# A change to a kernel

A Trainium2 kernel in raw Bass. Each change is traced through the code before it is run; then its result is given, and at the end why.

## The inputs

From the reference program:

~~~python
D_MODEL = 1024
BATCH = 1
SEQ = 1024
DEPTH = 1
DEC_BATCH = 8
DEC_SEQ = 8
PAST_LEN = 8192
PAGE_SIZE = 128
D_MIX = D_MODEL
POOL_WIDTH = D_MIX // 2
POOL_WINDOWS = (2, 4, 8, 16)
N_POOL_GROUPS = len(POOL_WINDOWS)
POOL_GROUP = POOL_WIDTH // N_POOL_GROUPS
POOL_BUF = max(POOL_WINDOWS) - 1
GLA_WIDTH = D_MIX - POOL_WIDTH
GLA_HEADS = 4
GLA_HEAD_V = GLA_WIDTH // GLA_HEADS
GLA_HEAD_K = GLA_HEAD_V // 2
GLA_KEY = GLA_HEADS * GLA_HEAD_K
GLA_GATE_RANK = 16
GLA_GATE_NORM = 16.0
GLA_CHUNK = 64
IN_SIZES = (POOL_WIDTH, GLA_KEY, GLA_KEY, GLA_WIDTH, GLA_GATE_RANK, GLA_WIDTH)
D_IN = sum(IN_SIZES)
D_FF = 2816
N_ADA = 9
EPS = 1e-6
kernel_name = "hymba_pool_gla_macaron_adaln_step"
_drawn_inputs = setup_inputs
def setup_inputs(seed: int = 0) -> dict:
    key = jax.random.key(seed)
    ks = jax.random.split(key, 24)
    def nrm(k, shape, scale=1.0):
        return jax.random.normal(k, shape, jnp.float32) * scale
    return {
        "x_prompt": nrm(ks[0], (BATCH, SEQ, D_MODEL)),
        "x_sample": nrm(ks[1], (DEC_BATCH, DEC_SEQ, D_MODEL)),
        "state_pool": nrm(ks[2], (DEPTH, DEC_BATCH, POOL_BUF, POOL_WIDTH)),
        "state_gla": nrm(ks[3], (DEPTH, DEC_BATCH, GLA_HEADS, GLA_HEAD_K, GLA_HEAD_V), 0.5),
        "c_prompt": nrm(ks[4], (BATCH, D_MODEL)),
        "c_sample": nrm(ks[5], (DEC_BATCH, D_MODEL)),
        "ln_ffn1": 1.0 + nrm(ks[6], (DEPTH, D_MODEL), 0.05),
        "ln_mix": 1.0 + nrm(ks[7], (DEPTH, D_MODEL), 0.05),
        "ln_ffn2": 1.0 + nrm(ks[8], (DEPTH, D_MODEL), 0.05),
        "w_ada": nrm(ks[9], (DEPTH, D_MODEL, N_ADA * D_MODEL), 0.5 * D_MODEL ** -0.5),
        "b_ada": nrm(ks[10], (DEPTH, N_ADA * D_MODEL), 0.01),
        "w_ffn1_up": nrm(ks[11], (DEPTH, D_MODEL, 2 * D_FF), D_MODEL ** -0.5),
        "w_ffn1_down": nrm(ks[12], (DEPTH, D_FF, D_MODEL), D_FF ** -0.5),
        "w_in": nrm(ks[13], (DEPTH, D_MODEL, D_IN), D_MODEL ** -0.5),
        "w_gk2": nrm(ks[14], (DEPTH, GLA_GATE_RANK, GLA_KEY), GLA_GATE_RANK ** -0.5),
        "b_gk2": nrm(ks[15], (DEPTH, GLA_KEY), 0.1),
        "w_pool": nrm(ks[16], (DEPTH, N_POOL_GROUPS, POOL_GROUP, POOL_GROUP), POOL_GROUP ** -0.5),
        "pool_scale": 1.0 + nrm(ks[17], (DEPTH, POOL_WIDTH), 0.1),
        "gla_norm": 1.0 + nrm(ks[18], (DEPTH, GLA_HEAD_V), 0.05),
        "w_out": nrm(ks[19], (DEPTH, D_MIX, D_MODEL), D_MIX ** -0.5),
        "w_ffn2_up": nrm(ks[20], (DEPTH, D_MODEL, 2 * D_FF), D_MODEL ** -0.5),
        "w_ffn2_down": nrm(ks[21], (DEPTH, D_FF, D_MODEL), D_FF ** -0.5),
        "ln_final": 1.0 + nrm(ks[22], (D_MODEL,), 0.05),
    }
def setup_inputs(seed=0):
    import zlib
    import numpy as np
    out = dict(_drawn_inputs(seed))
    spreads = {}
    factors = {'ln_ffn1': 5.772, 'ln_ffn2': 8.0, 'pool_scale': 9.245, 'gla_norm': 25.813}
    for name, (base, spread) in spreads.items():
        noise = np.random.default_rng([zlib.crc32(name.encode()), seed]).standard_normal(out[name].shape)
        drawn = base * np.exp(spread * noise) if base else spread * noise
        out[name] = __import__('jax').numpy.asarray(drawn.astype(out[name].dtype))
    for name, factor in factors.items():
        out[name] = (out[name] * factor).astype(out[name].dtype)
    return out
~~~

## The kernel

This version passes the check below. Parts that the changes do not touch are left out, as marked.

~~~python
from contextlib import ExitStack
import numpy as np
import concourse.bass as bass
from concourse import mybir
F32 = mybir.dt.float32
F32R = mybir.dt.float32r
U32 = mybir.dt.uint32
ALU = mybir.AluOpType
ACT = mybir.ActivationFunctionType
AXIS = mybir.AxisListType
P = 128
D = 1024
KT = D // P
SEQ = 1024
NSEQ, TSEQ = 8, 8
NS = NSEQ * TSEQ
TOK = SEQ + NS
F = 2816
FB = 2
NB = F // (FB * P)
CH0 = (0, 384, 768)
CHN = (384, 384, 320)
NC = 3
CMAX = 384
LASTP = CHN[2] - NS
HEADS, DK, DV = 4, 64, 128
GC = 64
PW = (2, 4, 8, 16)
HALO = 15
EW = HALO + LASTP + NSEQ * (HALO + TSEQ)
SB = HALO + LASTP
SW = HALO + TSEQ
EPS = 1e-6
NADA = 9
# ... lines 35 to 38 left out
PROJ = ([("glr", 0, V_GLR)] + [("k", j, V_K + P * j) for j in range(2)] + [("q", j, V_Q + P * j) for j in range(2)]
# ... lines 40 to 50 left out
_w = [[("p", _c, 3), ("p", _c, 4)] + [("w", _c - 1, _k) for _k in range(7)] for _c in range(NC)]
_p = [("p", 0, _u) for _u in range(10)]
NORMS = {3: (_p[:4], _p[5], _p[6:]), 4: (_w[1][:4], _w[1][4], _w[1][5:]), 5: (_w[2][:4], _w[2][4], _w[2][5:]),
# ... lines 54 to 56 left out
IDX = {(kind, j): i for i, (kind, j, _) in enumerate(PROJ)}
RING = 3
NMW = 3
NX = 9
PAIRS = (3, 3, 2)
HB = 272
HALF = 2 * HB
NF = F // P
Q_MIX, Q_F2 = 2, 5
NCOL = [(0, HALF), (HALF, HALF)] + [(CH0[_c], CHN[_c]) for _c in range(NC)] + [(0, HB), (HB, HB), (HALF, HALF)]
# ... lines 67 to 72 left out
KB = NF // 2
FH = KB * P
# ... lines 75 to 77 left out
DOWN = ((X21, (1, 0), ((0, 0),)),
# ... lines 79 to 84 left out
NSUB = 2 * len(DOWN)
NPT = NSUB * KB
NSTEP = NPT // 2
NXT = len(DOWN) * KB
NRES = 2 * NSUB
RES_HALF0 = 2 * 10
XRING = 16
DRING = 6
X_PLACE_FREE = (0, 0, 1, 1, 2, 2, 3, 3, 5, 5, 4, 4, 6, 6, 5, 5)
X_LEAD = 6
X_AT = [[2 * _s, 2 * _s + 1] if _s < X_LEAD else [_s + X_LEAD] if _s + X_LEAD < NXT else [] for _s in range(NSTEP)]
# ... lines 96 to 111 stand in the diff
for _u in range(1, len(ADA_AT)):
# ... lines 113 to 119 stand in the diff
NYST = 5
R_BADA, R_LN1, R_LNM, R_LN2, R_BGK, R_PS, R_GN, R_END = 0, 72, 80, 88, 96, 98, 102, 103
C_ID, C_SEQ, C_END = 0, 128, 136
C_RM, C_RATIO, C_CM, C_SM, CM_END = 0, 448, 508, 572, 636
def constants():
# ... lines 125 to 128 left out
    m[:, C_RM + CMAX:C_RM + CMAX + NS] = (np.arange(NS) % TSEQ != 0)
    for g, w in enumerate(PW):
# ... lines 131 to 133 left out
    m[:, C_SM:C_SM + GC] = (s <= t) & (s // TSEQ == t // TSEQ)
    c[:, C_SEQ:C_SEQ + NSEQ] = s // TSEQ == np.arange(NSEQ)[None]
    return c
class Steps:
# ... lines 138 to 149 left out
    def put(self, ins):
        self.n += 1
        ins.then_inc(self.sem, 1)
    def sync(self):
        self.eng.wait_ge(self.sem, self.n)
# ... lines 155 to 166 left out
def program(nc, i, o):
# ... lines 168 to 172 left out
    with es:
        xT = sb("xT", [P, KT, TOK])
# ... lines 175 to 177 left out
        ada = sb("ada", [P, NADA * KT, 9])
# ... lines 179 to 182 left out
        with ExitStack() as up:
            xo = sb("xo", [P, 2 * NPR, 2, 4, HB], F32R, up)
# ... lines 185 to 188 left out
            post = sb("post", [P, 2, 2, HB], F32, up)
            pp = sb("pp", [P, 3, 2, HB], F32, up)
            post1 = sb("post1", [P, 2, 2, HB], F32, up)
            xt = sb("xt", [P, 4, 2, HB], F32, up)
# ... lines 193 to 227 left out
        with ExitStack() as mix:
            E = sb("E", [P, 4, EW], F32, mix)
# ... lines 230 to 237 left out
            S = sb("S", [P, 3, 2, DV], F32, mix)
# ... lines 239 to 267 left out
        ps = [PS[:, b, :] for b in range(8)]
# ... lines 269 to 282 left out
        d_m = sem("down_step_done"); s_xacc = sem("residual")
# ... lines 284 to 310 left out
        def seqs(ap):
            return ap.rearrange("p (s t) -> p s t", t=TSEQ)
# ... lines 313 to 353 left out
        def half_combine(eng, half, n):
# ... lines 355 to 365 left out
            eng.tensor_tensor(y[:, out], y[:, a], y[:, b], ALU.add if n == 2 else ALU.subtract).then_inc(s_T, 1)
        def down_raw(s):
            return ws[:, (s % DRING) // 2, 512 * (s % 2):512 * (s % 2 + 1)]
        def down_slot(s):
            return (s + 1) % 4
# ... lines 371 to 391 left out
        def final_at(which, s):
            return FINAL_AT.get(s) if which == 1 else None
        def final_bank(t, a):
            return ps[FINAL_BANK[t] + a]
        def cols(w, c0):
            return w[:, c0:c0 + P].rearrange("(k p) n -> p k n", p=P)
# ... lines 398 to 402 left out
        def _(sp):
            sp.dma_start(cst[:, :], i["const"][:, 0:C_END]).then_inc(s_cst, 16)
            for t in range(NX):
# ... lines 406 to 438 left out
            def store_weights(blk, f):
                dst = wsum[:, :, bass.ds(blk[0] + KB * f, 1), :].rearrange("o p t n -> p o (t n)")
# ... lines 441 to 447 left out
            def visits(which, b):
# ... lines 449 to 452 left out
                for f in range(FB):
                    if first and which == 1:
                        sp.wait_ge(m_wsp, NU)
                        if f == 1:
                            sp.wait_ge(g_s0, NSEQ)
# ... lines 458 to 461 left out
                    elif first and f == 1:
                        sp.dma_start(o["pool_s"][0, :, 0:HALO - TSEQ, :], i["state_pool"][0, :, TSEQ:HALO, :]).then_inc(s_cp, 16)
# ... lines 464 to 472 left out
                    if f == 1 or not first:
                        store_act(blk, f)
                    if first and f == 0:
                        sp.wait_ge(s_ys, 2 * (which + 1))
# ... lines 477 to 487 stand in the diff
                        src = down[FH * kind[0] + P * k:FH * kind[0] + P * (k + 1), 512 * kind[1] + 256 * m:512 * kind[1] + 256 * (m + 1)]
                    sp.dma_start(raw[:, 256 * a:256 * (a + 1)], src).then_inc(d_w[s % DRING], 16)
            def load_part(which, n):
                j, k = divmod(n, KB)
                part = DOWN[j][0]
                if n < DRING:
                    sp.wait_ge(s_m, NPR * 2 * NB * (which + 1) - 5)
                else:
                    sp.wait_ge(d_alo, NXT * which + n - DRING + 1)
                blocks = KB * which + k + 1
                if part < XT1:
                    sp.wait_ge(h_st[STORED[part]], 16 * blocks)
                elif part == XT4 and k < KB - 1:
                    sp.wait_ge(h_st[STORED[part]], 32 * blocks + 16)
                else:
                    sp.wait_ge(h_st[STORED[part]], 32 * KB * (which + 1))
                sp.dma_start(araw[:, n % DRING, :], hidden[part, P * k:P * (k + 1), :]).then_inc(d_a[n % DRING], 16)
            def ada_piece(u, kk):
                sp.dma_start(down_ada(u)[:, kk, :], ada_unit(AU_FIRST + u)[:, kk, :]).then_inc(s_aD[u % 2], 16)
            def down_loads(which):
# ... lines 508 to 512 left out
                for n in range(DRING):
# ... lines 514 to 518 left out
                    for kk in range(KT):
                        ada_piece(0, kk)
                for n in range(DRING, X_EARLY):
                    load_part(which, n)
                for s in range(4, DRING):
# ... lines 524 to 530 stand in the diff
                        load_part(which, n)
                    if s == 13:
                        store_later_sums(blk)
                    for piece in ADA_PIECES[s] if which == 0 else ():
                        u, kk = divmod(piece, KT)
# ... lines 536 to 540 left out
                    if which == 1 and s == 24:
                        sp.wait_ge(s_m, NPR * 4 * NB)
                        sp.dma_start(lnf[:, :], i["ln_final"].rearrange("(a d) -> a d", a=1).broadcast_to([P, D])).then_inc(s_lnf, 16)
# ... lines 544 to 551 left out
            for g, (kind, c, u) in enumerate(UNITS):
                if g == NU - 3:
# ... lines 554 to 556 left out
                    sp.dma_start(o["pool_s"][0, :, HALO - TSEQ:HALO, :], rows[NS:2 * NS, :]).then_inc(m_ust, 16)
# ... lines 558 to 561 left out
                if g < NMW:
                    sp.wait_ge(d_wlo, (74, 76, NSTEP)[g])
# ... lines 564 to 567 left out
                if g == NMW - 1:
                    sp.wait_ge(d_m, NPT)
                    sp.wait_ge(s_xacc, NRES)
                    sp.dma_start(cmx[:, :], i["const"][:, C_END:C_END + CM_END]).then_inc(m_ld, 16)
                    sp.dma_start(wg[:, :], i["w_gk2"]).then_inc(m_ld, 16)
                if g == 9:
                    sp.dma_start(wp[:, :, :], i["w_pool"].rearrange("g p n -> p g n")).then_inc(m_ld2, 16)
                    sp.dma_start(rows[0:NSEQ * HALO, :], i["state_pool"].rearrange("a b r d -> (a b r) d")).then_inc(m_ld2, 16)
                    for j in range(2):
                        sp.dma_start(S0[:, j, :, :], i["state_gla"][0, :, 2 * j:2 * j + 2, :, :]
# ... lines 578 to 584 stand in the diff
            sp.wait_ge(m_ust, 32)
            sp.wait_ge(m_st, 64)
            sp.wait_ge(s_cp, 16)
        @block.tensor
        def _(pe):
            def split_product(out, w_hi, w_lo, x_hi_, x_lo_, depth, x_ready=None):
                for k in range(depth):
                    if x_ready is not None:
                        pe.wait_ge(n_lo, x_ready + k + 1)
                    for a, (l, r) in enumerate(((w_hi, x_hi_), (w_hi, x_lo_), (w_lo, x_hi_))):
                        mm = pe.matmul(out, l(k), r(k), start=(k == 0 and a == 0), stop=(k == depth - 1 and a == 2))
                return mm
            def ada_rows(bank, k, w):
                q = k % 4
                return pe.matmul(bank[32 * q:32 * q + 32, :], csT[:, k, :], w, start=(k < 4), stop=(k >= 4))
            def ada_select(bank, sums):
                for a in range(4):
                    mm = pe.transpose(bank[:, P * a:P * (a + 1)], sums[:, P * a:P * (a + 1)], ident)
                mm.then_inc(s_asel, 1)
# ... lines 604 to 608 left out
            def row_factors(half):
                pe.wait_ge(r_dg, half + 1)
                for h in range(2):
                    at = HALF * half + HB * h
                    for t in range(at // P, -(-(at + HB) // P)):
                        w, c0, c1 = P if t < 8 else NS, max(at, P * t), min(at + HB, P * (t + 1))
                        mm = pe.matmul(norm_bank(half)[:, h, c0 - at:c1 - at], ones[0:w, :], diag[0:w, t, c0 - P * t:c1 - P * t],
                                       start=True, stop=True)
                mm.then_inc(n_ss, 1)
            def square_sums(k0, k1):
                half, bank = 3, norm_bank(Q_F2 + 2)
                for k in range(k0, k1):
                    pe.wait_ge(f_sq, k + 1)
                    for t in range(2):
                        mm = pe.matmul(bank[:, t, :], ones[:, :], y_tile(half, k)[:, t], start=(k == 0), stop=(k == KT - 1))
                    if k == KT - 1:
                        mm.then_inc(n_ss, 1)
            def up(which, blk, f, j, first, halves=(0, 1)):
# ... lines 627 to 635 left out
                if first and which == 1 and j < 4:
                    pe.wait_ge(m_x, KT * NC - (j == 0))
                    if j == 1:
                        pe.wait_ge(g_s0, NSEQ)
# ... lines 640 to 644 left out
                if first:
                    for h in halves:
                        pe.wait_ge(x_lo[h], NPR * which + SPLIT_AT[j] + 1)
                for k in range(4):
                    for a, (w, x) in enumerate(((woh, 0), (woh, 1), (wol, 0))):
                        for h in halves:
                            mm = pe.matmul(pair(j)[:, h, :], w[:, s, P * k:P * (k + 1)], x_operand(h, j, x)[:, k, :],
                                           start=(k == 0 and a == 0), stop=(k == 3 and a == 2))
                if 1 in halves:
                    mm.then_inc(s_m, 1)
# ... lines 655 to 664 left out
            def down_start(which, q):
                if q < 2:
                    pe.wait_ge(s_c, NPR * 2 * NB * (which + 1) - 1 + q)
                else:
                    pe.wait_ge(s_xacc, NRES * which + 2 * (q - 1))
                if which == 0 and q:
                    pe.wait_ge(s_ada, AU_FIRST + ADA_IN[q])
                if which == 0 and q == 13:
                    pe.wait_ge(n_v, Q_MIX + 1)
# ... lines 674 to 693 stand in the diff
                    u = ada_step(which, s)
                    if u is not None:
                        pe.wait_ge(s_aD[u % 2], 16 * KT * (u // 2 + 1))
                        if ADA_SUB[u]:
                            pe.wait_ge(s_xacc, 2 * ADA_SUB[u] - 1 + ADA_HIGH[u])
# ... lines 699 to 706 left out
                        pe.wait_ge(s_aevc, AU_FIRST + u + 1)
                        ada_select(ada_banks(u)[1], aev1)
                    if which == 0 and s == ONES_AT:
                        pe.wait_ge(s_xacc, 24)
# ... lines 711 to 717 stand in the diff
                for k in range(KT):
                    mm = pe.transpose(final_bank(t, k // 4)[0:w, P * (k % 4):P * (k % 4 + 1)], xT[:, k, P * t:P * t + w], ident)
                mm.then_inc(s_ft, 1)
            pe.wait_ge(s_cst, 16)
            for t in range(NX):
                pe.wait_ge(s_x[t], 16)
                n = P if t < 8 else NS
                for a in range(2):
                    bank = 2 + (2 * t + a) % 4
                    if 2 * t + a >= 4:
                        pe.wait_ge(s_trev, 2 * t + a - 3)
                    for k in range(4):
                        mm = pe.transpose(ps[bank][:, n * k:n * k + n], x_rows(t)[0:n, P * (4 * a + k):P * (4 * a + k + 1)],
                                          cst[0:n, C_ID:C_ID + n])
                    mm.then_inc(s_tr, 1)
            pe.wait_ge(s_small, 16 * 9)
            pe.transpose(ps[0][:, 0:R_END], vin[:, :], cst[0:R_END, C_ID:C_ID + R_END]).then_inc(s_tr, 1)
            for k in range(KT):
                mm = pe.transpose(ps[1][:, 9 * k:9 * k + 9], cin[:, P * k:P * (k + 1)], cst[0:9, C_ID:C_ID + 9])
            mm.then_inc(s_tr, 1)
            pe.wait_ge(s_ones, 2)
            pe.wait_ge(s_trev, 2 * NX)
# ... lines 740 to 757 left out
            def unit(g):
                kind, c, u = UNITS[g]
                pe.wait_ge(m_wsp, g + 1)
                if g == 0:
                    pe.wait_ge(s_xacc, NRES - 2)
# ... lines 763 to 772 left out
            def turn_v(c, h):
# ... lines 774 to 779 left out
                for t in range(PAIRS[c] + (c == 2)):
                    w = NS if c == 2 and t == 2 else P
                    mm = pe.transpose(ps[5 + h % 2][0:w, P * t:P * (t + 1)], vtmp[:, P * t:P * t + w], ident)
                mm.then_inc(m_vt, 1)
            def keys_scores(c, p):
# ... lines 785 to 793 left out
                for h in range(HEADS):
                    r = slice(DK * (h % 2), DK * (h % 2) + DK)
                    for a in range(w // GC):
                        cc = slice(P * p + GC * a, P * p + GC * (a + 1))
                        mm = pe.matmul(ps[3 + h % 2][GC * a:GC * (a + 1), GC * (h // 2):GC * (h // 2 + 1)],
                                       ks[r, h // 2, cc], qs[r, h // 2, cc], start=True, stop=True)
                mm.then_inc(g_at, 1)
            def update(c, p):
# ... lines 802 to 804 left out
                for a in range(2):
                    for h in range(HEADS):
                        mm = pe.matmul(ps[3 + a][DK * (h % 2):DK * (h % 2) + DK, P * (1 + h // 2):P * (2 + h // 2)],
                                       kdT[GC * a:GC * (a + 1), DK * h:DK * (h + 1)],
                                       vs[GC * a:GC * (a + 1), p, DV * h:DV * (h + 1)], start=True, stop=True)
                    mm.then_inc(g_u, 1)
            def output(c, p):
# ... lines 812 to 824 left out
                for h2 in range(2):
# ... lines 826 to 828 left out
                    if t < 8:
                        for a in range(2):
                            for h in pair:
                                r = slice(DK * (h % 2), DK * (h % 2) + DK)
                                mm = pe.matmul(ob(h)[:, GC * a:GC * (a + 1)], S[r, (2 * t + a) % 3, h2, :],
                                               qs[r, h2, P * p + GC * a:P * p + GC * (a + 1)], start=False, stop=(a == 1))
                    else:
                        for s in range(NSEQ):
                            for h in pair:
                                r = slice(DK * (h % 2), DK * (h % 2) + DK)
                                mm = pe.matmul(ob(h)[:, TSEQ * s:TSEQ * (s + 1)], S0[r, h2, s, :],
                                               qs[r, h2, P * p + TSEQ * s:P * p + TSEQ * (s + 1)], start=False, stop=(s == NSEQ - 1))
                mm.then_inc(g_o, 1)
# ... lines 842 to 851 left out
            def after(c, g):
# ... lines 853 to 864 left out
                mm = pe.matmul(ps[3 + g % 2][:, 0:np_], wp[:, g, :], E[:, g, HALO:HALO + np_], start=True, stop=True)
                if c == 2:
                    mm = pe.matmul(ps[3 + g % 2][:, np_:n], wp[:, g, :], sample_u(g), start=True, stop=True)
                mm.then_inc(m_z, 1)
                if c == 2 and g == 2:
# ... lines 870 to 873 left out
                    for k in range(4):
                        mm = pe.transpose(ps[5][0:HALO, P * k:P * (k + 1)], halo[:, k, :], ident)
                    mm.then_inc(m_ut, 1)
                    for k in range(4):
                        mm = pe.transpose(ps[6][0:NS, P * k:P * (k + 1)], vtmp[:, NS * k:NS * (k + 1)], ident)
                    mm.then_inc(m_ut, 1)
            def sample_update(s):
# ... lines 881 to 885 left out
                for h in range(HEADS):
                    mm = pe.matmul(ps[3 + s % 2][DK * (h % 2):DK * (h % 2) + DK, P * (h // 2):P * (h // 2 + 1)],
# ... lines 888 to 890 left out
            for g, (kind, c, u) in enumerate(UNITS):
# ... lines 892 to 925 left out
                if c == 2 and u == 11:
                    pe.wait_ge(n_v, 7)
                    for k in range(4):
                        mm = pe.transpose(ps[7][:, 120 * k:120 * (k + 1)], rows[0:120, P * k:P * (k + 1)],
# ... lines 930 to 944 left out
            for t in range(FINAL_TAIL, NX):
                pe.wait_ge(s_xacc, 2 * NRES)
# ... lines 947 to 950 left out
        def _(act):
# ... lines 952 to 982 left out
            def half_square(half, k):
                act.activation(y_tile(half, k), parts(xT[:, k, HALF * (half % 2):HALF * (half % 2 + 1)]), ACT.Square).then_inc(f_sq, 1)
            def half_shift(half, k0, k1):
                for k in range(k0, k1):
                    act.wait_ge(y_k[half % 2], scaled_at(half) + k + 1)
                    sh, gain = ada[:, 6 * KT * (half // 2) + k, 0:1], coef[:, 2 * (half // 2), k, 0:1]
                    y = y_tile(half, k)
                    act.activation(y, y, ACT.Identity, bias=sh, scale=gain).then_inc(y_sh[half % 2], 1)
            def part_shift(q, k0, k1):
                t = q - Q_F2
                for k in range(k0, k1):
                    act.wait_ge(y_k[0], KT + KT * t + k + 1)
                    y = y_tile(2, k)[:, t]
                    act.activation(y, y, ACT.Identity, bias=ada[:, 6 * KT + k, 0:1]).then_inc(y_sh[0], 1)
            def norm_squares(q, k_from=0, k_to=KT):
                c0, n = NCOL[q]
                for k in range(k_from, k_to):
# ... lines 1000 to 1003 left out
                    act.activation(square(q, k)[:, 0:n], xT[:, k, c0:c0 + n], ACT.Square).then_inc(n_sq, 1)
# ... lines 1005 to 1015 left out
            def norm_high(q, k_from, k_to):
# ... lines 1017 to 1022 left out
                sh = ada[:, 3 * KT:4 * KT, :]
# ... lines 1024 to 1036 left out
            def visits(which, b):
                blk = (b, NB * which)
                for f in range(FB):
                    first = isinstance(b, int) and b == 0 and f == 0
                    last = isinstance(b, int) and b == NB - 1 and f == 1
# ... lines 1042 to 1054 left out
                    if not last:
# ... lines 1056 to 1061 left out
                    if not last:
                        w_high(*next_visit(blk, f), 1)
            def part_high(which, n):
                act.wait_ge(d_a[n % DRING], 16 * ring_count(which, n, NXT))
                if n < XRING:
                    act.wait_ge(s_m, NPR * 2 * NB * (which + 1) - 6 + X_PLACE_FREE[n])
                else:
                    j, k = divmod(n - XRING, KB)
                    act.wait_ge(d_m, NPT * which + 2 * KB * j + KB + k + 1)
                act.activation(xr[:, x_slot(n), 0, :], araw[:, n % DRING, :], ACT.Copy).then_inc(d_ahi, 1)
            def down_high(which, s):
                act.wait_ge(d_w[s % DRING], 32 * ring_count(which, s, NSTEP))
                if s >= 4:
                    act.wait_ge(d_m, NPT * which + 2 * (s - 3))
                else:
# ... lines 1077 to 1083 stand in the diff
                    if s:
                        down_high(which, s)
                    if which == 0 and SQ_AT <= s < SQ_AT + KT:
                        if s == SQ_AT:
                            act.wait_ge(s_xacc, RES_HALF0)
# ... lines 1089 to 1102 left out
            for t in range(NX):
# ... lines 1104 to 1107 left out
                step.put(act.activation((pp, post)[t % 2].rearrange("p a b n -> p (a b n)")[0:w, 0:D], x_rows(t)[0:w, :], ACT.Square,
                                        accum_out=row_stat(0, t, t + 1)[0:w, :]))
            step.sync()
            for lo, hi in ((0, 5), (5, NX)):
                act.activation(row_stat(1, lo, hi), row_stat(0, lo, hi), ACT.Sqrt, scale=1.0 / D, bias=EPS).then_inc(n_ln, 1)
            act.wait_ge(s_tr, 2 * NX + 2)
# ... lines 1114 to 1137 left out
            act.wait_ge(d_m, NPT - 4)
            mix_hi(0)
            act.wait_ge(d_m, NPT)
# ... lines 1141 to 1171 left out
            for g, (kind, c, u) in enumerate(UNITS):
# ... lines 1173 to 1192 left out
                if kind == "p":
                    name, j, _ = PROJ[u]
                    bank = ps[g % RING]
                    if name == "glr":
                        if c:
                            act.wait_ge(m_vt, 4 * c)
                        act.activation(glr[0:16, 0:n], bank[0:16, 0:n], ACT.Copy).then_inc(m_ev, 1)
                    elif name == "k":
                        act.activation(ks[:, j, 0:n], bank[:, 0:n], ACT.Copy).then_inc(m_ev, 1)
                    elif name == "q":
                        act.activation(qs[:, j, 0:n], bank[:, 0:n], ACT.Copy).then_inc(m_ev, 1)
                    elif name == "v":
# ... lines 1205 to 1208 left out
                        act.activation(vtmp[:, 0:n], bank[:, 0:n], ACT.Copy).then_inc(m_ev, 1)
# ... lines 1210 to 1219 left out
                    else:
                        if c:
                            act.wait_ge(g_lo, c)
                        act.activation(og[:, j, 0:n], bank[:, 0:n], ACT.Silu).then_inc(m_ev, 1)
# ... lines 1224 to 1278 left out
        def _(gp):
# ... lines 1280 to 1350 left out
            for c in range(NC):
# ... lines 1352 to 1357 left out
                for g in range(4):
# ... lines 1359 to 1365 left out
                    for k in range(g + 1):
# ... lines 1367 to 1369 left out
                        ins = gp.tensor_tensor(dst[:, lo:W], src[:, lo:W], src[:, lo - (1 << k):W - (1 << k)], ALU.add)
                        if k < g or c == 0:
                            step(ins)
                    if c == 0:
                        ins = gp.tensor_tensor(dst[:, HALO:2 * HALO], dst[:, HALO:2 * HALO],
# ... lines 1375 to 1381 left out
        def _(dve):
# ... lines 1383 to 1400 left out
            def combine(blk, f, n):
# ... lines 1402 to 1414 left out
                dve.tensor_tensor(out, kept, pair((1, 2, 3, 4, 4, 5, 6)[n]), ALU.add).then_inc(s_c, 1)
# ... lines 1416 to 1428 left out
            def half_scale(half, k0, k1):
# ... lines 1430 to 1434 left out
                for k in range(k0, k1):
                    dve.tensor_tensor(y_tile(half, k), parts(xT[:, k, HALF * h:HALF * (h + 1)]), R, ALU.mult).then_inc(y_k[h], 1)
# ... lines 1437 to 1441 left out
            def norm(q, part):
# ... lines 1443 to 1454 left out
                def scaled(k):
                    yb = tb(3 + k % 2)
                    ins = dve.scalar_tensor_tensor(out=yb[:, 0:m], in0=xT[:, k, CH0[c]:CH0[c] + m], scalar=co[:, k, 0:1],
                                                   in1=R[:, 0:m], op0=ALU.mult, op1=ALU.mult)
                    if c == 2:
# ... lines 1460 to 1462 left out
                        ins = dve.tensor_tensor(seqs(yb[:, m:n]), seqs(yb[:, m:n]),
# ... lines 1464 to 1475 left out
                ins = dve.scalar_tensor_tensor(out=hl[c][:, k, 0:m], in0=yb[:, 0:m], scalar=sh[:, k, 0:1],
                                               in1=hh[c][:, k, 0:m].bitcast(F32), op0=ALU.add, op1=ALU.subtract)
                if c == 2:
                    ins = dve.tensor_tensor(hl[c][:, k, m:n], yb[:, m:n], hh[c][:, k, m:n].bitcast(F32), ALU.subtract)
                ins.then_inc(n_lo, 1)
            def norm_factor(q):
# ... lines 1482 to 1485 left out
                dve.tensor_scalar(v, norm_bank(q), 1.0 / D, EPS, ALU.mult, ALU.add)
# ... lines 1487 to 1489 left out
                dve.scalar_tensor_tensor(out=R, in0=t3, scalar=1.5, in1=y, op0=ALU.add, op1=ALU.mult).then_inc(n_v, 1)
                dve.wait_ge(n_v, q + 1)
            def add_residual(bank, k, c, gain, done):
                m = CHN[c] if c < 2 else LASTP
                xs = xT[:, k, CH0[c]:CH0[c] + m]
                ins = dve.scalar_tensor_tensor(out=xs, in0=bank[:, 0:m], scalar=ada[:, gain + k, 0:1], in1=xs, op0=ALU.mult, op1=ALU.add)
                if c == 2:
                    t = rt[:, k % 2, :]
                    step(dve.tensor_tensor(seqs(t), seqs(bank[:, m:m + NS]),
                                           ada[:, gain + k, 1:9].unsqueeze(2).broadcast_to([P, NSEQ, TSEQ]), ALU.mult))
                    ins = dve.tensor_tensor(xT[:, k, SEQ:TOK], xT[:, k, SEQ:TOK], t, ALU.add)
                ins.then_inc(done, 1)
            def ada_sums(bank, dst):
                dve.tensor_copy(dst[:, :], bank[:, :]).then_inc(s_aevc, 1)
            def ada_store(n, bank):
                if n:
                    dve.wait_ge(s_ada, n)
                step(dve.tensor_reduce(out=arow[:, :, :], in_=bank.rearrange("p (a q s) -> p a s q", a=4, q=4)[:, :, 0:9, :],
                                       axis=AXIS.X, op=ALU.add))
                dve.tensor_tensor(ada[:, bass.ds(n * 4, 4), :], arow[:, :, :],
                                  vec[:, bass.ds(n * 4, 4)].unsqueeze(2).broadcast_to([P, 4, 9]), ALU.add).then_inc(s_ada, 1)
            def visits(which, b):
                blk = (b, NB * which)
                for f in range(FB):
                    first = isinstance(b, int) and b == 0 and f == 0
                    last = isinstance(b, int) and b == NB - 1 and f == 1
# ... lines 1516 to 1535 left out
                    if not last:
# ... lines 1537 to 1541 left out
                    if not last:
# ... lines 1543 to 1547 left out
                    if last:
# ... lines 1549 to 1553 left out
            def part_low(which, n):
                dve.wait_ge(d_ahi, NXT * which + n + 1)
                dve.tensor_tensor(xr[:, x_slot(n), 1, :], araw[:, n % DRING, :], xr[:, x_slot(n), 0, :].bitcast(F32),
                                  ALU.subtract).then_inc(d_alo, 1)
            def down_low(which, s):
# ... lines 1559 to 1569 stand in the diff
                    xs = parts(xT[:, k, 0:HALF])
# ... lines 1571 to 1588 stand in the diff
                    if s > 1:
                        down_low(which, s)
                    if s in (6, 7):
                        combine_parts(combine_later, s - 4)
                    u = ada_step(which, s - 4)
# ... lines 1594 to 1596 left out
                    u = ada_step(which, s - 2)
                    if u is not None:
                        dve.wait_ge(s_apc, KT * (AU_FIRST + u + 1))
                        dve.wait_ge(s_asel, AU_FIRST + u)
                        ada_sums(ada_banks(u)[0], aev1)
# ... lines 1602 to 1608 stand in the diff
                        norm_coef(1, 4, R_LNM)
                    if which == 0 and s == RSQ_AT + 1:
                        norm_factor(Q_MIX)
                    if which == 0 and RSQ_AT + 2 <= s < RSQ_AT + 6:
                        for part in ((1, 2, 3), (4, 5), (6, 7), (8, 9))[s - RSQ_AT - 2]:
                            norm(Q_MIX, part)
                    if which == 0 and s == NSTEP - 1:
                        dve.wait_ge(s_ada, NAU)
                        norm_coef(2, 7, R_LN2)
                        half_gain(8, 0, KT)
                    t = final_at(which, s - 2)
                    if t is not None:
# ... lines 1621 to 1628 stand in the diff
            def final(t):
                if t == 0:
                    dve.wait_ge(s_lnf, 16)
                w = P if t < 8 else NS
# ... lines 1633 to 1635 left out
                step(dve.tensor_scalar(r[:, 5:6], r[:, 2:3], 1.0 / D, EPS, ALU.mult, ALU.add))
                step(dve.tensor_tensor(r[:, 6:7], r[:, 4:5], r[:, 4:5], ALU.mult))
                step(dve.scalar_tensor_tensor(out=r[:, 6:7], in0=r[:, 6:7], scalar=-0.5, in1=r[:, 5:6], op0=ALU.mult, op1=ALU.mult))
                step(dve.scalar_tensor_tensor(out=r[:, 7:8], in0=r[:, 6:7], scalar=1.5, in1=r[:, 4:5], op0=ALU.add, op1=ALU.mult))
                if t >= NYST:
                    dve.wait_ge(s_out[t % NYST], 16 * (t // NYST))
                for a in range(2):
                    ins = dve.scalar_tensor_tensor(out=yst[0:w, t % NYST, 512 * a:512 * (a + 1)], in0=final_bank(t, a)[0:w, :],
                                                   scalar=r[:, 7:8], in1=lnf[0:w, 512 * a:512 * (a + 1)], op0=ALU.mult, op1=ALU.mult)
                ins.then_inc(s_fo, 1)
            def keys_scores(c, p):
# ... lines 1647 to 1658 left out
                for a in range(w // GC):
                    r = slice(GC * a, GC * (a + 1))
                    for h2 in range(2):
                        ins = dve.copy_predicated(attS[r, h2:4:2, r],
                                                  cmx[r, mask:mask + GC].bitcast(U32).unsqueeze(1).broadcast_to([GC, 2, GC]),
                                                  ps[3 + h2][r, 0:2 * GC].rearrange("p (j n) -> p j n", j=2))
                ins.then_inc(g_am, 1)
            def states(c, p):
                for a in range(2):
# ... lines 1668 to 1673 left out
                    for j in range(2):
                        ins = dve.scalar_tensor_tensor(out=S[:, (g + 1) % 3, j, :], in0=S[:, g % 3, j, :],
                                                       scalar=dec[:, j, 2 * p + a:2 * p + a + 1],
                                                       in1=ps[3 + a][:, P * (1 + j):P * (2 + j)], op0=ALU.mult, op1=ALU.add)
                    ins.then_inc(g_s, 1)
            def gated(c, p):
# ... lines 1680 to 1683 left out
                for h2 in range(2):
                    gate = og[:, h2:4:2, P * p:P * p + w]
                    ins = dve.scalar_tensor_tensor(out=gate, in0=ps[5 + h2][:, 0:2 * P].rearrange("p (j n) -> p j n", j=2)[:, :, 0:w],
                                                   scalar=vec[:, R_GN:R_GN + 1], in1=gate, op0=ALU.mult, op1=ALU.mult)
                ins.then_inc(g_w, 1)
            def normed(c, p):
# ... lines 1690 to 1698 left out
                dve.tensor_scalar(V, ps[7][:, 0:q4], 1.0 / DV, EPS, ALU.mult, ALU.add)
# ... lines 1700 to 1702 left out
                step(dve.scalar_tensor_tensor(out=R, in0=T3, scalar=1.5, in1=Y, op0=ALU.add, op1=ALU.mult))
                dve.wait_ge(g_w, t + 1)
                for h2 in range(2):
                    gate = og[:, h2:4:2, P * p:P * p + w]
                    ins = dve.tensor_tensor(gate, R[:, 2 * w * h2:2 * w * (h2 + 1)].rearrange("p (j n) -> p j n", j=2), gate, ALU.mult)
# ... lines 1708 to 1770 left out
            def sample_state(s):
                dve.wait_ge(g_su, s + 1)
                for j in range(2):
                    ins = dve.scalar_tensor_tensor(out=S0[:, j, s, :], in0=S0[:, j, s, :], scalar=dec[:, j, 4 + s:5 + s],
# ... lines 1775 to 1844 left out
            for g, (kind, c, u) in enumerate(UNITS):
# ... lines 1846 to 1884 left out
                if kind == "p":
# ... lines 1886 to 1895 left out
                    if u == 6:
                        dve.wait_ge(m_pa, 4 * c + 3)
                        ins = dve.tensor_tensor(chunks(bs, c, 0), bl[:, :, 0:nc_].unsqueeze(3).broadcast_to([P, 2, nc_, GC]), chunks(bs, c, 0), ALU.subtract)
                        if c == 2:
                            ins = dve.tensor_tensor(chunks(bs, c, 1), bl[:, :, nc_:nc_ + NSEQ].unsqueeze(3).broadcast_to([P, 2, NSEQ, TSEQ]),
# ... lines 1901 to 1968 left out
~~~

## The check

Each version is built for the chip and then run in the instruction-level simulator with its race detector on. The run must end, and the outputs must be finite and agree with the reference within bounds. A version can fail by a data race, a semaphore race, a deadlock, NaN or inf, wrong values, a read of memory that it has not written, or a refusal by the build. The simulator fills memory that was never written with NaN and refuses most reads of bytes that still belong to an earlier tile.

## Change 1, to the kernel above

~~~diff
--- before.py
+++ after.py
@@ -96,16 +96,24 @@
 X_EARLY = X_LEAD + 3
 X_LOAD = [[] if _s < X_LEAD else list(range(X_EARLY + (3 * (_s - X_LEAD) + 1) // 2, X_EARLY + (3 * (_s - X_LEAD + 1) + 1) // 2))
           if _s < 2 * X_LEAD else [_s + X_LEAD] if _s + X_LEAD < NXT else [] for _s in range(NSTEP)]
-def sub_of(t):
-    return t // KB
-RES_AT = [[] for _ in range(NSTEP + 2)]
-for _q in range(NSUB):
-    _end = (KB * _q + KB - 1) // 2 + 2
-    _items = [(_q, _i, _d) for _i in range(2) for _d in range(len(DOWN[_q // 2][2]))]
-    for _n, _it in enumerate(_items):
-        RES_AT[min(_end + _n // 2, NSTEP + 1)].append(_it)
+LAST_T = 12 * KB
+STEPS = (NSTEP, NSTEP + KB)
+X_AT += [[]] * KB
+X_LOAD += [[]] * KB
+def sub_of(which, t):
+    return 12 + (t - LAST_T) // NF if which and t >= LAST_T else t // KB
+def by_token_quarter(which, q):
+    return which == 1 and q >= 12
+def sub_end(which, q):
+    return LAST_T + NF * (q - 11) if by_token_quarter(which, q) else KB * (q + 1)
+RES_AT = [[[] for _ in range(_n + 2)] for _n in STEPS]
+for _w in range(2):
+    for _q in range(NSUB):
+        _items = [(_q, _i, _d) for _i in range(2) for _d in range(2 if by_token_quarter(_w, _q) else len(DOWN[_q // 2][2]))]
+        for _n, _it in enumerate(_items):
+            RES_AT[_w][min((sub_end(_w, _q) - 1) // 2 + 2 + _n // 2, STEPS[_w] + 1)].append(_it)
 ADA_AT = [2, 7, 13, 17, 19, 24, 29, 35, 40, 45, 51, 56, 62, 67]
-ADA_SUB = [sub_of(2 * _s + 1) for _s in ADA_AT]
+ADA_SUB = [sub_of(0, 2 * _s + 1) for _s in ADA_AT]
 ADA_HIGH = [_n in (4, 13) for _n in range(len(ADA_AT))]
 ADA_IN = [sum(_a < _q for _a in ADA_SUB) for _q in range(NSUB)]
 ADA_PIECES = [[] for _ in range(NSTEP)]
@@ -113,7 +121,7 @@
     _lo, _hi = (ADA_AT[_u - 2] + 10, ADA_AT[_u] + 3) if _u > 1 else (7, 9)
     for _k in range(KT):
         ADA_PIECES[_lo + _k * (_hi - _lo + 1) // KT].append(KT * _u + _k)
-FINAL_AT = {57: 0, 58: 1, 62: 2, 63: 3}
+FINAL_AT = {57: 0, 58: 1, 62: 2, 63: 3, 80: 4, 82: 5}
 FINAL_BANK = (4, 6, 0, 2, 0, 2, 4, 6, 0)
 FINAL_TAIL = len(FINAL_AT)
 SQ_AT, ONES_AT, RSQ_AT = 59, 68, 70
@@ -477,11 +485,12 @@
                     weight_parts(down, blk, f)
             def load_weights(which, down, s):
                 raw = down_raw(s)
-                kind = DOWN[s // KB][1]
+                quarters = by_token_quarter(which, sub_of(which, 2 * s))
+                kind = DOWN[6 if quarters else s // KB][1]
                 if isinstance(kind, int):
                     sp.wait_ge(s_wst, 16 * NF * (which + 1))
                 for a in range(2):
-                    m, k = divmod(2 * (s % KB) + a, KB)
+                    m, k = (a, s % KB) if quarters else divmod(2 * (s % KB) + a, KB)
                     if isinstance(kind, int):
                         src = wsum[kind, :, KB * m + k, :]
                     else:
@@ -524,7 +533,7 @@
                     sp.wait_ge(s_wlo, NPR * 2 * done)
                     load_weights(which, down, s)
                 store_act(blk, 0)
-                for s in range(DRING, NSTEP):
+                for s in range(DRING, STEPS[which]):
                     sp.wait_ge(d_wlo, NSTEP * which + s - DRING + 1)
                     load_weights(which, down, s)
                     for n in X_LOAD[s]:
@@ -578,7 +587,7 @@
                                      .rearrange("s h d e -> (h d) s e")).then_inc(m_ld2, 16)
             every_visit(sp, 1, visits)
             down_loads(1)
-            for t in range(FINAL_TAIL, NX):
+            for t in range(4, NX):
                 store_y(t)
             for k in range(NYST):
                 sp.wait_ge(s_out[k], 16 * len(range(k, NX, NYST)))
@@ -674,20 +683,27 @@
                 if which == 1 and q in (11, 12):
                     pe.wait_ge(s_fo, 2 * (q - 10))
             def down(which):
-                for s in range(NSTEP):
+                for s in range(STEPS[which]):
                     pe.wait_ge(d_wlo, NSTEP * which + s + 1)
                     for t in (2 * s, 2 * s + 1):
-                        q, k = divmod(t, KB)
+                        q = sub_of(which, t)
+                        if by_token_quarter(which, q):
+                            k, part = divmod((t - LAST_T) % NF, 2)
+                            halves, bank = (q - 12,), 4 * (q % 2) + 2 * part
+                        else:
+                            k, part = t % KB, 0
+                            halves, bank = (0, 1), 4 * (q % 2)
                         n = KB * (q // 2) + k
-                        if q % 2 == 0:
+                        if q % 2 == 0 and part == 0:
                             pe.wait_ge(d_alo, NXT * which + n + 1)
-                        if k == 0:
+                        if k == 0 and part == 0:
                             down_start(which, q)
                         c0 = 256 * (t % 2)
                         for m in range(2):
                             for a, (l, x) in enumerate(((woh, 0), (woh, 1), (wol, 0))):
-                                for h in range(2):
-                                    mm = pe.matmul(ps[4 * (q % 2) + 2 * m + h][:, 0:HB], l[:, down_slot(s), c0 + P * m:c0 + P * (m + 1)],
+                                for h in halves:
+                                    out = ps[bank + (m if len(halves) == 1 else 2 * m + h)][:, 0:HB]
+                                    mm = pe.matmul(out, l[:, down_slot(s), c0 + P * m:c0 + P * (m + 1)],
                                                    xr[:, x_slot(n), x, HB * h:HB * (h + 1)],
                                                    start=(k == 0 and a == 0), stop=(k == KB - 1 and a == 2))
                         mm.then_inc(d_m, 1)
@@ -711,7 +727,7 @@
                         ones_sum(Q_MIX)
                     t = final_at(which, s)
                     if t is not None:
-                        pe.wait_ge(s_xacc, NRES + 2 * sub_of(2 * s + 1))
+                        pe.wait_ge(s_xacc, NRES + 2 * sub_of(which, 2 * s + 1))
                         final_turn(t)
             def final_turn(t):
                 w = P if t < 8 else NS
@@ -1077,7 +1093,7 @@
                     act.wait_ge(s_m, NPR * 2 * NB * (which + 1) - (1, 0, 0, 0)[s])
                 act.activation(woh[:, down_slot(s), :], down_raw(s), ACT.Copy).then_inc(d_whi, 1)
             def down(which):
-                for s in range(NSTEP):
+                for s in range(STEPS[which]):
                     for n in X_AT[s]:
                         if n >= 3:
                             part_high(which, n)
@@ -1559,11 +1575,16 @@
                 dve.wait_ge(d_whi, NSTEP * which + s + 1)
                 dve.tensor_tensor(wol[:, down_slot(s), :], down_raw(s), woh[:, down_slot(s), :].bitcast(F32), ALU.subtract).then_inc(d_wlo, 1)
             def down_residual(which, q, m, d):
-                dests = DOWN[q // 2][2]
-                dh, th = dests[d]
-                k, b = 4 * dh + 2 * (q % 2) + m, 4 * (q % 2) + 2 * m
+                quarters = by_token_quarter(which, q)
+                if quarters:
+                    last, dh, th = d == 1, d, 1
+                    k, b = 2 * m + d, 4 * (q % 2) + 2 * m + d
+                else:
+                    dests = DOWN[q // 2][2]
+                    last, (dh, th) = d == len(dests) - 1, dests[d]
+                    k, b = 4 * dh + 2 * (q % 2) + m, 4 * (q % 2) + 2 * m
                 gain = (2, 8)[which] * KT + k
-                dve.wait_ge(d_m, NPT * which + KB * (q + 1))
+                dve.wait_ge(d_m, NPT * which + sub_end(which, q))
                 if NRES * which + 2 * q:
                     dve.wait_ge(s_xacc, NRES * which + 2 * q + (m if th else 0))
                 if th == 0:
@@ -1571,18 +1592,23 @@
                     ins = dve.scalar_tensor_tensor(out=xs, in0=PS[:, b:b + 2, 0:HB], scalar=ada[:, gain, 0:1], in1=xs, op0=ALU.mult, op1=ALU.add)
                 else:
                     t, n1 = rt[:, dh, :], HB - NS
-                    step.put(dve.tensor_tensor(seqs(t), seqs(ps[b + 1][:, n1:HB]), ada[:, gain, 1:9].unsqueeze(2).broadcast_to([P, NSEQ, TSEQ]),
-                                               ALU.mult))
+                    with_samples = not quarters or q == 13
+                    if with_samples:
+                        step.put(dve.tensor_tensor(seqs(t), seqs(ps[b if quarters else b + 1][:, n1:HB]),
+                                                   ada[:, gain, 1:9].unsqueeze(2).broadcast_to([P, NSEQ, TSEQ]), ALU.mult))
                     for h, w in ((0, HB), (1, n1)):
-                        xs = xT[:, k, HALF + HB * h:HALF + HB * h + w]
-                        dve.scalar_tensor_tensor(out=xs, in0=ps[b + h][:, 0:w], scalar=ada[:, gain, 0:1], in1=xs, op0=ALU.mult, op1=ALU.add)
-                    step.sync()
-                    ins = dve.tensor_tensor(xT[:, k, SEQ:TOK], xT[:, k, SEQ:TOK], t, ALU.add)
-                if d == len(dests) - 1:
+                        if not quarters or h == q - 12:
+                            xs = xT[:, k, HALF + HB * h:HALF + HB * h + w]
+                            ins = dve.scalar_tensor_tensor(out=xs, in0=ps[b if quarters else b + h][:, 0:w], scalar=ada[:, gain, 0:1], in1=xs,
+                                                           op0=ALU.mult, op1=ALU.add)
+                    if with_samples:
+                        step.sync()
+                        ins = dve.tensor_tensor(xT[:, k, SEQ:TOK], xT[:, k, SEQ:TOK], t, ALU.add)
+                if last:
                     ins.then_inc(s_xacc, 1)
             def down(which):
                 combine_later = (NB - 1, NB * which)
-                for s in range(1, NSTEP):
+                for s in range(1, STEPS[which]):
                     for n in X_AT[s]:
                         if n >= 3:
                             part_low(which, n)
@@ -1602,7 +1628,7 @@
                     if which == 0 and s in (7, 12):
                         dve.wait_ge(s_ada, AU_FIRST + (1 if s == 7 else 2))
                         half_gain(2, 0 if s == 7 else 4, 4 if s == 7 else 8)
-                    for item in RES_AT[s]:
+                    for item in RES_AT[which][s]:
                         down_residual(which, *item)
                     if which == 0 and s == 58:
                         dve.wait_ge(s_ada, 10)
@@ -1621,8 +1647,8 @@
                         final(t)
                 if which == 0:
                     mix_lo(0)
-                for at in (NSTEP, NSTEP + 1):
-                    for item in RES_AT[at]:
+                for at in (STEPS[which], STEPS[which] + 1):
+                    for item in RES_AT[which][at]:
                         down_residual(which, *item)
                 if which == 0:
                     mix_lo(1)
~~~

### Trace

1. The diff in order.
 - Constants: `LAST_T = 12 * KB`, `STEPS`, longer `X_AT` and `X_LOAD`, new `sub_of`, `by_token_quarter` and `sub_end`, and `RES_AT` per pass.
 - `ADA_SUB` calls `sub_of(0, ...)`. `FINAL_AT` gains 80:4 and 82:5, so `FINAL_TAIL` becomes 6.
 - `load_weights`: new kind and `(m, k)`; buffer `ws`, semaphores `d_w`.
 - The SP loop runs to `STEPS[which]`; the tail stores start at 4.
 - PE `down`: banks, halves, `d_m`, `d_alo`. Its final turn waits through `sub_of(which, ...)`.
 - ACT and DVE loop to `STEPS[which]`. `down_residual` gains a quarter form touching `xT`, `rt` and `s_xacc`.

2. Sizes. F = 2816 gives NF = 22 and KB = 11. The uses of q = 13 and of `DOWN[6]` give NSUB = 14, NPT = 154, NSTEP = 77, NXT = 77, NRES = 28. So LAST_T = 132 and STEPS = (77, 88). In pass 1, t = 132..153 is sub 12 and t = 154..175 is sub 13; `sub_end` gives 154 and 176. For q < 12, `(KB*(q+1)-1)//2+2` equals the old `_end`. Pass 0 is therefore unchanged.

3. Weights. Does each step hold the columns that PE uses? At s = 66, 2s = 132, so quarters holds with k = 0 and a = 0, 1 selecting columns 0..255 and 256..511. At s = 76, k = 10; at s = 77, k = 0 again; at s = 87, k = 10. PE at t = 132 gets divmod(0, 2) = (0, 0) and c0 = 0; at t = 133, k = 0, part = 1, c0 = 256; at t = 175, divmod(21, 2) = (10, 1). They match. At s = 65, 2s = 130 keeps the old form, with rest 20 and 21, m = 1. Consistent.

4. Weight rings. SP waits `d_wlo >= 77 + s - 5` before refilling raw slot s % 6, whose last reader is low split s-6. At s = 87 this is 159, reached by splits 0..81 of pass 1, and s-6 = 81. The hi/lo slots are (s+1)%4: ACT waits `d_m >= 154 + 2*(s-3)`, which is completion of step s-4. At s = 87 this is 322, against PE's final 330. `ring_count`'s body is left out; its target for s >= 77 cannot be checked on the printed lines.

5. Hidden-part ring. Do parts 66..76 survive a second pass by sub 13? Parts stop at NXT = 77 and the ring holds 16, so nothing overwrites them: the eleven padding entries are empty. Part 76 reuses part 60's slot after `d_m >= 154 + 110 + 11 + 5 + 1` = 281, and part 60's last use is t = 110+11+5 = 126, count 127. PE waits `d_alo >= 77 + 66 + k + 1` at part 0 of q = 12, and sub 13 follows in PE order. DVE reaches part 66+k at s = 60+k, before step 66+k. No cycle arises here.

6. Banks and accumulation. q = 12 writes 0,1 (part 0) and 2,3 (part 1); q = 13 writes 4..7. Each bank holds one group of width 272, within 512 fp32, with `start` at its own k = 0 and `stop` at k = 10. The Trainium skill's PSUM page says a first matmul clears the whole bank's bits; no second open group shares a bank, so nothing is lost. `down_start(1, 12)` waits `s_xacc >= 28+22` = 50 and `s_fo >= 4`; q = 13 waits 52, so q = 11 has left banks 4..7.

7. Residual mapping. Matmul `m` in `part` holds columns 256*part + 128*m, block 2*part+m, in bank 4*(q%2)+2*part+m. DVE's item (m, d) takes k = 2*m+d and bank `4*(q%2)+2*m+d`: the same. Tokens: q = 12 covers 544..815; q = 13 covers 816..1023 plus samples from bank columns 208..271. The fixed `th = 1` and first feature half assume that DOWN[6] has the single destination (0, 1); that entry is left out. The old final turns of tokens 0..511 after count 28+20 agree with th = 1 for the last entries. The dh value stays unproven, though nothing contradicts it.

8. Residual counts. `RES_AT[1]` puts q = 12's four items at 153//2+2 = 78, 78, 79, 79, and q = 13's at 175//2+2 = 89, with later ones clamped to 89. The loop ends at 87 and the tail visits 88 and 89, so none is lost. Waits on `d_m` are 154+154 = 308 and 330, the latter the exact total. Increments come only at d = 1: 53, 54, 55, 56. The waits 52+m and 54+m are met by preceding items. The end 56 equals 2*NRES, which the tail final turns need.

9. Race on `rt`? q = 12 uses no samples and makes neither put nor sync, so the step count stays paired. For q = 13, `rt[:, 0]` and `rt[:, 1]` are refilled at m = 1 after `s_xacc >= 55`, the completion of the m = 0, d = 1 add. The skill's PSUM page calls the Vector queue strict FIFO, so the earlier d = 0 add is behind it too. The sample add follows `step.sync()`. The multiply takes one PSUM tensor and one SBUF tensor, which is legal.

10. Early final turns. Does token tile 4 or 5 read unfinished columns? Tile 4 is tokens 512..639 and tile 5 is 640..767, both below 816. At s = 80, sub_of(1, 161) = 13, so PE waits 28+26 = 54: all of q = 12. At s = 82 the wait is the same. Count 54 comes at DVE step 79. DVE steps 78 and 79 need d_m 308, which PE gives at the end of step 76, so PE and DVE do not block each other. Banks 0,1 and 2,3 were released by that residual, while PE then writes only 4..7.

11. DVE finals fall at steps 82 and 84, inside 88. Tile 5 needs yst slot 0 and `s_out[0] >= 16`, from the store of tile 0, which SP must issue before its tail. The in-loop store lines and the ACT statistics lines are left out. If the in-loop store follows `final_at` at a short delay, tiles 4 and 5 would be stored twice; the literal 4 in `for t in range(4, NX)` fits a store placed too late to catch them. With that, all nine tiles are stored once. Tile 8 reuses bank 0 after tile 4 as before; its wait is left out too.

12. Weighing. The riskiest new access is PE's transpose into banks 0..3 during sub 13, closed by `pe.wait_ge(s_xacc, NRES + 2 * sub_of(which, 2 * s + 1))` with value 54. Columns, banks, counts and rings agree at first, middle and last trips. The remaining doubt sits in omitted lines: DOWN[6]'s destination, `ring_count`, and the in-loop stores. The forecast is a pass.

Verdict before the run: it passes the check (chance of passing: 82 in 100).

### Result

The version passed the check. It also gave the right result on a Trainium2 chip.

## Why change 1 passed

A near version deadlocked:

~~~text
DeadlockException: Deadlock detected!
simulate(): machine quiescent with 5 timeline(s) still parked — deadlock:
  The program has branches, so an instruction said to be still to come may never run.
  Core 0: SP is stuck at I-1919 (EventSemaphore, just after kernel.py:558): y_stored0 (Sem237) is 16 and must be >= 32. Everything found on this core that adds to it has run; SP I-1806 (DMACopy, kernel.py:558) is the last in program order.
  Core 0: PL is stuck at I-17814 (EventSemaphore, just after kernel.py:1319): barrier_Pool_Activation_PE_DVE_SP_gather (Sem96) is 3 and must be >= 4. SP I-17811 (Drain) would add 1, but comes 5 instructions after I-1919, where SP is stuck.
[cut]
~~~

From that version to this one:

~~~diff
--- before.py
+++ after.py
@@ -588,5 +588,5 @@
             every_visit(sp, 1, visits)
             down_loads(1)
-            for t in range(FINAL_TAIL, NX):
+            for t in range(4, NX):
                 store_y(t)
             for k in range(NYST):
~~~

The easiest place to break is the split of output stores between `down_loads(1)` and the tail. `FINAL_AT` gains tiles 4 and 5, so `FINAL_TAIL` becomes 6. PE's tail loop `for t in range(FINAL_TAIL, NX):` uses that constant for the tiles whose final transposes are still to come, but on SP it no longer says which tiles are still unstored. `for t in range(4, NX):` keeps tiles 4 and 5 in the tail.

SP finally waits `16 * len(range(k, NX, NYST))` on each slot. Slot 0 serves tiles 0 and 5, so it needs 32. With `range(FINAL_TAIL, NX)` the near version's tail stores only 6, 7 and 8. Its message gives `y_stored0` as 16 where 32 is needed, with every increment found already run, so tile 5's store was never issued. The Pool barrier line follows from SP being stuck. Slot 4 would lack tile 4 likewise, but SP stops before that wait, so this is inferred. The deciding rule, that a wait must not exceed the increments issued, comes from code and message.

The new early transposes are ordered too: at steps 80 and 82 PE waits 28 + 26 = 54, which is all of sub 12, before using banks 0 to 3, while sub 13 writes 4 to 7.

The trace in hindsight. The forecast was right. Steps 10 and 11 decided it: count 54 frees banks 0 to 3, and the tail from 4 stores the two tiles. Step 7 has one false count: "The old final turns of tokens 0..511 after count 28+20". Only tiles 0 and 1 wait for 48; tiles 2 and 3, at steps 62 and 63, wait for 28 + 22 = 50. Step 11 guessed at the left-out in-loop stores and weighed a double store, without computing the 32 that slot 0's last wait demands. The near message settles that tile 5 is not stored before the tail; for tile 4 that is likely. Steps 4 and 7 rested on the left-out `ring_count` and `DOWN[6]`; the pass shows no fault there.

To carry over. When a change moves tiles from a tail loop into an earlier pipeline, list for each tile which loop computes it and which loop stores it, then compare the stores per slot with the final semaphore waits.
